# A change to a kernel

A Trainium2 kernel in Tile. Each change is traced through the code before it is run; then its result is given, and at the end why.

## The inputs

From the reference program:

~~~python
D_MODEL = 1024
BATCH = 1
SEQ = 256
DEPTH = 2
GRID_W = 64
CTX_LEN = 256
MIX_WIDTH = D_MODEL
F_WIDTH = D_MODEL // 4
F_GROUPS = 4
F_GROUP_DIM = F_WIDTH // F_GROUPS
ATT_WIDTH = D_MODEL // 2
ATT_HEADS = 4
V_DIM = ATT_WIDTH // ATT_HEADS
QK_DIM = V_DIM // 2
ATT_SCALE = QK_DIM ** -0.5
Q_BLOCK = 128
ROPE_HALF = QK_DIM // 2
ROPE_FREQS = ROPE_HALF // 2
ROPE_BASE = 10000.0
LRU_WIDTH = D_MODEL // 4
LRU_BLOCKS = 4
LRU_BLOCK_DIM = LRU_WIDTH // LRU_BLOCKS
LRU_C = 8.0
CONV_W = 4
CONV_LEFT = (CONV_W - 1) // 2
Q_OFF = F_WIDTH
K_OFF = Q_OFF + ATT_HEADS * 2 * QK_DIM
V_OFF = K_OFF + ATT_HEADS * 2 * QK_DIM
Y_OFF = V_OFF + ATT_WIDTH
R_OFF = Y_OFF + LRU_WIDTH
IN_WIDTH = R_OFF + LRU_WIDTH
N_GROUPS = 4
EXPERTS_PER_GROUP = 8
N_EXPERTS = N_GROUPS * EXPERTS_PER_GROUP
TOP_K = 2
D_EXPERT = D_MODEL // 2
MOE_BLOCK = 256
N_MOD = 6
EPS = 1e-6
kernel_name = 'hybrid_fourier_diffattn_rglru_hmoe_dit'
~~~

The reference program's inputs, by name, type and shape:

~~~text
x: float32 [1, 256, 1024]
c: float32 [1, 1024]
ctx: float32 [1, 256, 1024]
c_ctx: float32 [1024]
w_mod: float32 [2, 1024, 6144]
b_mod: float32 [2, 6144]
norm1_g: float32 [2, 1024]
norm2_g: float32 [2, 1024]
w_in: float32 [2, 1024, 2304]
q_norm_g: float32 [2, 64]
k_norm_g: float32 [2, 64]
lambda_q1: float32 [2, 64]
lambda_k1: float32 [2, 64]
lambda_q2: float32 [2, 64]
lambda_k2: float32 [2, 64]
subln_g: float32 [2, 128]
conv_w: float32 [2, 4, 256]
conv_b: float32 [2, 256]
gate_a_w: float32 [2, 2, 4, 64, 64]
gate_a_b: float32 [2, 2, 256]
gate_x_w: float32 [2, 2, 4, 64, 64]
gate_x_b: float32 [2, 2, 256]
lru_lambda: float32 [2, 2, 256]
w_out: float32 [2, 1024, 1024]
w_group: float32 [2, 1024, 4]
b_group: float32 [2, 4]
w_router: float32 [2, 1024, 32]
b_router: float32 [2, 32]
w1: float32 [2, 32, 1024, 512]
w3: float32 [2, 32, 1024, 512]
w2: float32 [2, 32, 512, 1024]
~~~

## The kernel

This version passes the check below. Parts that the changes do not touch are left out, as marked.

~~~python
import math
from contextlib import ExitStack
import concourse.bass as bass
import concourse.tile as tile
from concourse import mybir
from concourse._compat import with_exitstack
FT = mybir.dt.float32
FR = mybir.dt.float32r
BF = mybir.dt.bfloat16
I32 = mybir.dt.int32
AF = mybir.ActivationFunctionType
OP = mybir.AluOpType
AX = mybir.AxisListType
ET = mybir.EngineType
D = 1024
LAYERS = 2
NE = 32
EPS = 1e-6
CAP = 64
N_S = 22
N_W = 11
RING = 1024
IDENT, SELCOL, IOTA, THR, NEGH, ENDA = 0, 128, 224, 288, 295, 299
UTRI, ONES = 0, 128
DFTD, CT, ST, COS, SIN, ENDB = 0, 256, 768, 1280, 1408, 1536
# ... lines 26 to 53 left out
):
    nc = tc.nc
    dbg = dbg or {}
    V, A, G, PE, SP = nc.vector, nc.scalar, nc.gpsimd, nc.tensor, nc.sync
    pp = ctx.enter_context(tc.tile_pool(name="persist", bufs=1))
    sp = ctx.enter_context(tc.tile_pool(name="slots", bufs=N_S))
    wp = ctx.enter_context(tc.tile_pool(name="work", bufs=N_W))
    tp = ctx.enter_context(tc.tile_pool(name="tiny", bufs=1))
    qp = ctx.enter_context(tc.tile_pool(name="psum", bufs=8, space=bass.MemoryType.PSUM))
    def S(dt=FT):
        return sp.tile([128, 2048], dt, name="s", tag="s")
    def W(dt=FT):
        return wp.tile([128, 512], dt, name="w", tag="w")
    def PS():
        return qp.tile([128, 512], FT, name="ps", tag="ps")
    def tiny(shape, tag, bufs=2, dt=FT):
        return tp.tile(shape, dt, name=tag, tag=tag, bufs=bufs)
    def f(ap):
        return ap.bitcast(FT)
    def v3(ap, b):
        return ap.rearrange("p (a b) -> p a b", b=b)
    def mm(o, l, r, start, stop):
        PE.matmul(o, l, r, start=start, stop=stop)
    def tap(name, ap):
        if name in dbg:
            G.dma_start(dbg[name], ap)
    xres = S(), pp.tile([128, 2 * D], FT, name="xres")
    def xr_(tt, c=slice(0, D)):
        return xres[tt // 2][:, tt % 2 * D + c.start:tt % 2 * D + c.stop]
    ca = pp.tile([128, ENDA], FT, name="ca")
    ch = W()[:, 0:128]
    cv = pp.tile([128, CV_END], FT, name="cv")
# ... lines 86 to 92 left out
    ident = ca[:, IDENT:IDENT + 128]
    negh = ca[:, NEGH:NEGH + 4]
    def cvs(a, n):
        return cv[:, a:a + n]
    def rpow(o, a, n):
        G.tensor_tensor(out=o, in0=a, in1=negh[:, 0:n], op=OP.pow)
# ... lines 99 to 101 left out
    def issue(n):
        while state["issued"] < min(n, len(stream)):
            key, src, kk = stream[state["issued"]]
            t = S()
            dst = t[:, 0:2048].rearrange("p (k f) -> p k f", k=kk)
            for i, one in enumerate(src if isinstance(src, list) else [src]):
                SP.dma_start(dst[:, i * one.shape[1]:(i + 1) * one.shape[1]], one)
            loaded[key] = t
            state["issued"] += 1
    def take(key):
        while key not in loaded:
            issue(state["issued"] + 1)
        t = loaded.pop(key)
        state["used"] += 1
        return t
    def ahead(n):
        issue(min(state["used"] + n, state["lim"]))
    def kp(ap):
        return ap.rearrange("(k p) f -> p k f", p=128)
    def s_mod(l, n):
        for h in range(2):
            stream.append((("mod", l, n, h), kp(w_mod[l, h * 512:(h + 1) * 512, n * 512:(n + 1) * 512]), 4))
    def s_in(l, a, n, name, hs=(0, 1)):
        if n == 512:
            for h in hs:
                stream.append((("in", l, name, h), kp(w_in[l, h * 512:(h + 1) * 512, a:a + 512]), 4))
        else:
            stream.append((("in", l, name, 0), kp(w_in[l, :, a:a + n]), 8))
    def s_out(l):
        for c in range(2):
            cs = slice(c * 512, (c + 1) * 512)
            stream.append((("out", l, c, 0), [kp(w_out[l, 0:256, cs]), kp(w_out[l, 768:1024, cs])], 4))
            stream.append((("out", l, c, 1), kp(w_out[l, 256:768, cs]), 4))
    def s_exp(l, e):
        for h in range(2):
            stream.append((("w1", l, e, h), kp(w1[l, e, h * 512:(h + 1) * 512, :]), 4))
            stream.append((("w3", l, e, h), kp(w3[l, e, h * 512:(h + 1) * 512, :]), 4))
        for h in range(2):
            stream.append((("w2", l, e, h), kp(w2[l, e, h * 256:(h + 1) * 256, :]), 2))
# ... lines 141 to 153 left out
        for _, l, n in plan[name, 0]:
            s_mod(l, n)
    for _, l, n in plan["att", 0]:
# ... lines 157 to 165 left out
        for _, l, n in plan[name, 1]:
            s_mod(l, n)
    for _, l, n in plan["att", 1]:
# ... lines 169 to 174 left out
    A.dma_start(lv[:, 0:512].rearrange("p (l v d) -> p l v d", l=2, v=4),
                lamv[None].to_broadcast([128, 2, 4, 64]))
    bm = pp.tile([128, 512], FT, name="bm")
    A.dma_start(bm, b_rows)
    ps = PS()
    PE.transpose(ps[:, 0:CV_END], ch[0:CV_END, :], ident[0:CV_END, 0:CV_END])
    V.tensor_copy(cv, ps[:, 0:CV_END])
    utri = pp.tile([128, 128], BF, name="utri")
    ones = pp.tile([128, 128], BF, name="ones")
    V.tensor_copy(utri, cu[:, UTRI:UTRI + 128])
    V.tensor_copy(ones, cu[:, ONES:ONES + 128])
    self = pp.tile([128, 3], FR, name="self")
    V.tensor_copy(self[:, 0:2], ca[:, SELCOL:SELCOL + 2])
    V.tensor_copy(self[:, 2:3], cu[:, ONES:ONES + 1])
    cond = pp.tile([128, 8, 32], FT, name="cond")
    V.memset(cond, 0.0)
    A.activation(cond[:, :, 0:2].rearrange("p k c -> p c k"), cvs(CV_C, 16).rearrange("p (c k) -> p c k", c=2), AF.Silu)
    hb = pp.tile([128, 16], FT, name="hb")
    sp4 = pp.tile([128, 8], FT, name="sp4")
    lam = pp.tile([128, 2], FT, name="lam")
    subg = pp.tile([128, 2], FT, name="subg")
    def small_terms():
        V.tensor_scalar(hb, cvs(CV_GA, 16), 0.5, None, op0=OP.mult)
# ... lines 198 to 201 left out
        V.tensor_tensor(out=lb, in0=la, in1=lam8, op=OP.min)
        A.activation(lb, lb, AF.Exp)
        V.tensor_scalar(lc, lb, 2.0, None, op0=OP.add)
# ... lines 205 to 212 left out
        V.tensor_scalar(la, la, 0.0, 4.0, op0=OP.max, op1=OP.mult)
        V.scalar_tensor_tensor(sp4, pol, 8.0, la, op0=OP.mult, op1=OP.add)
# ... lines 215 to 218 left out
        V.reduce_sum(ls, lprv, axis=AX.X)
# ... lines 220 to 227 left out
    ab1 = [pp.tile([128, 2, 8, 2], FT, name=f"ab1_{l}") for l in range(LAYERS)]
    bc = {}
    def bcast(pb, col, parts):
        for j, e in enumerate(parts):
            mm(pb, self[:, col:col + 1].to_broadcast([128, 128]), e, j == 0, j == 1)
    def run(g, n=99):
        for _ in range(n):
            if next(g, run) is run:
                return
    def mod_pe(l, n):
# ... lines 238 to 240 left out
        if n >= 4:
            r = l * 8 + n - 4
            mm(ps[0:32, :], ident[:, r:r + 1].to_broadcast([128, 32]), bm, True, False)
        for k in range(8):
            q = 32 * (k % 4)
# ... lines 246 to 248 left out
        if n < 4:
            e = W()
            A.copy(e, ps)
        else:
            e = W(FR), W(FR)
            A.copy(e[0], ps)
            V.tensor_sub(e[1], ps, f(e[0]))
        yield
        yield from mod_rows(l, n, e, g)
    def mod_chunk(l, n):
        g = mod_pe(l, n)
        run(g, 2)
        return lambda: run(g)
    def mod_vec(l, n):
        t = [take(("mod", l, n, 0)), take(("mod", l, n, 1))]
        g = norm2_row(l, n)
        r = l * 8 + n - 4
        for c in range(2 if l == 0 else 1):
            acc = W()
            V.tensor_scalar(acc, bm, ident[:, r:r + 1], None, op0=OP.mult)
            for k in range(8):
                w = t[k // 4][:, (k % 4) * 512:(k % 4 + 1) * 512]
                V.scalar_tensor_tensor(acc, w, cond[:, k, c:c + 1], acc, op0=OP.mult, op1=OP.add)
                if k % VK == VK - 1:
                    yield
            e = W(FR), W(FR)
            A.copy(e[0], acc)
            yield
            V.tensor_sub(e[1], acc, f(e[0]))
            yield
            pb = PS()
            bcast(pb, 2, e)
            yield
            mod_evac(l, n, c, pb, g)
    def mod_of(spec):
        return mod_pe(*spec[1:]) if spec[0] == 1 else mod_vec(*spec[1:])
    def norm2_row(l, n):
        if n // 2 != 4:
            return None
        g = W()
        A.dma_start(g, norm2_g[l:l + 1, n % 2 * 512:(n % 2 + 1) * 512].to_broadcast([128, 512]))
        return g
    def mod_rows(l, n, e, g):
        if n < 4:
            pc = PS()
            for j in range(4):
                mm(pc[:, 2 * j:2 * j + 96], e[:, j * 128:(j + 1) * 128], ca[:, SELCOL:SELCOL + 96], True, True)
            yield
            which, h = n // 2, n % 2
            dst = ab1[l][:, which, h * 4:(h + 1) * 4, :]
            b = cvs(CV_BM + 16 * l + 8 * which + 4 * h, 4)
            V.tensor_tensor(out=dst, in0=pc[:, 0:8].rearrange("p (a c) -> p a c", c=2),
                            in1=b[:, :, None].to_broadcast([128, 4, 2]), op=OP.add)
            if which == 1:
                g1 = cvs(CV_N1 + 8 * l + 4 * h, 4)
                V.tensor_scalar(dst, dst, 1.0, None, op0=OP.add)
                V.tensor_tensor(out=dst, in0=dst, in1=g1[:, :, None].to_broadcast([128, 4, 2]), op=OP.mult)
            return
        for c in range(2 if l == 0 else 1):
            pb = PS()
            bcast(pb, c, e)
            yield
            mod_evac(l, n, c, pb, g)
            yield
    def mod_evac(l, n, c, src, g):
# ... lines 314 to 323 left out
        else:
            A.copy(dst, src)
    def rstd_of(tts, tag):
        ss = tiny([128, 4], tag + "s", 2)
        rs = tiny([128, 4], tag + "r", 2)
        return ss, rs
    def stats(tt, junk, ss, rs):
        A.activation(junk, xr_(tt), AF.Square, accum_out=ss[:, tt:tt + 1])
        G.tensor_scalar(ss[:, tt:tt + 1], ss[:, tt:tt + 1], 1.0 / D, EPS, op0=OP.mult, op1=OP.add)
        rpow(rs[:, tt:tt + 1], ss[:, tt:tt + 1], 1)
    def norm1(l):
        xn = [S(), S()]
        ss, rs = rstd_of(4, "n1")
        for tt in range(4):
            o = xn[tt // 2][:, (tt % 2) * D:(tt % 2 + 1) * D]
            stats(tt, o, ss, rs)
            V.tensor_scalar(o, xr_(tt), rs[:, tt:tt + 1], None, op0=OP.mult)
        return xn
    def xpose(xn, d):
        ps = PS()
        for tt in range(4):
            a = (tt % 2) * D + d * 128
            PE.transpose(ps[:, tt * 128:(tt + 1) * 128], xn[tt // 2][:, a:a + 128], ident)
        return ps
    def hmake(l, src, d, hh, hl):
        t = W()
        for c in range(2):
            cs = slice((1 - c) * 256, (2 - c) * 256)
            A.activation(t[:, cs], src[:, cs], AF.Identity, bias=ab1[l][:, 0, d, c:c + 1], scale=ab1[l][:, 1, d, c:c + 1])
        o = slice((d % 4) * 512, (d % 4 + 1) * 512)
        V.tensor_copy(hh[d // 4][:, o], t)
        V.tensor_sub(hl[d // 4][:, o], t, f(hh[d // 4][:, o]))
    def split(src, n=512):
        wh, wl = W(FR), W(FR)
        A.copy(wh[:, 0:n], src)
        G.tensor_sub(wl[:, 0:n], src, f(wh[:, 0:n]))
        return wh, wl
    def win(l, name, n, hh, hl, outs):
        per = 4 if n == 512 else 8
        t, ws = [None], {}
        def prep(k):
            if k in ws or k > 7:
                return
            if k % per == 0:
# ... lines 368 to 372 left out
            else:
                w = W(FR)
                ws[k] = w[:, 0:n], w[:, n:2 * n]
                A.copy(ws[k][0], src)
                G.tensor_sub(ws[k][1], src, f(ws[k][0]))
        def step(k, part=None):
            prep(k)
            wh, wl = ws[k]
            a = hh[k // 4][:, (k % 4) * 512:(k % 4 + 1) * 512]
            b = hl[k // 4][:, (k % 4) * 512:(k % 4 + 1) * 512]
            for o, first, i, ts in outs[slice(*part) if part else slice(0, 4)]:
                cs = slice(i * 128, (i + 1) * 128)
                if first:
                    mm(o, wh[:, cs], a[:, ts], k == 0, False)
# ... lines 387 to 394 left out
    def mixer(l):
        last = l == LAYERS - 1
        tok = slice(256, 512) if last else slice(0, 512)
        qts = (2, 3) if last else (0, 1, 2, 3)
        nt = len(qts)
        tw, t0 = nt * 128, qts[0]
        def halves(dt=FT):
            if not last:
                return S(dt), S(dt)
            t = S(dt)
            return t[:, 0:D], t[:, D:2 * D]
        def qsl(ap, tt):
            return v3(ap, tw)[:, :, (tt - t0) * 128:(tt - t0 + 1) * 128]
# ... lines 408 to 411 left out
        def rope_tables(i):
            for j in range(2):
                V.tensor_mul(cg[:, i, j], cb[:, COS + j * 64:COS + (j + 1) * 64], qkg[:, i])
                gsw = qkg[:, i].rearrange("p (h s e) -> p h s e", h=2, s=2)
                sn = cb[:, SIN + j * 64:SIN + (j + 1) * 64].rearrange("p (h s e) -> p h s e", h=2, s=2)
                so = sg[:, i, j].rearrange("p (h s e) -> p h s e", h=2, s=2)
                for s in range(2):
                    V.tensor_mul(so[:, :, s], sn[:, :, s], gsw[:, :, 1 - s])
        xn = norm1(l)
        hh, hl = [S(FR), S(FR)], [S(FR), S(FR)]
        if l == 0:
            px = [xpose(xn, d) for d in range(4)]
            xt = S()
            for d in range(4, 8):
                ps = xpose(xn, d)
                (V.tensor_copy if d % 2 else A.copy)(xt[:, (d - 4) * 512:(d - 3) * 512], ps)
            mod_chunk(0, 2)()
            mod_chunk(0, 0)()
        else:
            px = {d: xpose(xn, d) for d in range(2)}
        py = [PS(), PS()]
        pr = [PS(), PS()]
        pf = [None, None]
        ry = win(l, "ry", 512, hh, hl,
                 [(py[0][:, tok], True, 0, tok), (py[1][:, tok], True, 1, tok),
                  (pr[0], True, 2, slice(0, 512)), (pr[1], True, 3, slice(0, 512))])
        A.dma_start(qkg, qk_g[l:l + 1].to_broadcast([128, 2, 64]))
        ry.prep(0)
        fouts = []
        fw = win(l, "f", 256, hh, hl, fouts)
        for d in range(8):
            hmake(l, px[d] if l or d < 4 else xt[:, (d - 4) * 512:(d - 3) * 512], d, hh, hl)
            if l and d < 6:
                px[d + 2] = xpose(xn, d + 2)
            if d == 0:
                pf = [PS(), PS()]
                fouts += [(pf[j][:, tok], True, j, tok) for j in range(2)]
            fw.prep(d)
            if d == 0:
# ... lines 451 to 469 left out
        def conv(h):
            u = pr[h].rearrange("p (s t) -> p s t", s=2)
            o = xr[:, h * 512:(h + 1) * 512].rearrange("p (s t) -> p s t", s=2)
            cw = CV_CW + 8 * l + h
            V.tensor_scalar(o, u, cvs(cw + 2, 1), cvs(CV_CB + 2 * l + h, 1), op0=OP.mult, op1=OP.add)
            V.scalar_tensor_tensor(o[:, :, 1:], u[:, :, :-1], cvs(cw, 1), o[:, :, 1:], op0=OP.mult, op1=OP.add)
            V.scalar_tensor_tensor(o[:, :, :-1], u[:, :, 1:], cvs(cw + 4, 1), o[:, :, :-1], op0=OP.mult, op1=OP.add)
            V.scalar_tensor_tensor(o[:, :, :-2], u[:, :, 2:], cvs(cw + 6, 1), o[:, :, :-2], op0=OP.mult, op1=OP.add)
        def conv_gelu(h):
            y2 = W()
            A.activation(y2[:, tok], py[h][:, tok], AF.Square)
            conv(h)
            yield
            yo = yg[:, h * 512:(h + 1) * 512]
            V.tensor_scalar(y2[:, tok], y2[:, tok], 0.044715, 1.0, op0=OP.mult, op1=OP.add)
            V.tensor_mul(y2[:, tok], y2[:, tok], py[h][:, tok])
            yield
            A.activation(y2[:, tok], y2[:, tok], AF.Tanh, scale=math.sqrt(2.0 / math.pi))
            yield
            V.scalar_tensor_tensor(yo[:, tok], y2[:, tok], 1.0, py[h][:, tok], op0=OP.add, op1=OP.mult)
        ufz = S()
        uf = ufz[:, 0:512], ufz[:, 512:D]
        for j in range(2):
            A.copy(uf[j][:, tok], pf[j][:, tok])
        lru = {}
        def lru_load(h):
            gw = W()
            A.dma_start(gw.rearrange("p (g d o) -> p g d o", g=2, d=2), gates[l, h])
            lru[h] = gw
        def lru_gates(h, d):
            if d == 0:
                lru[h] = S(), S(), lru[h]
            s1, s2, gw = lru[h]
            la, lg = s1[:, d * 512:(d + 1) * 512], s1[:, 1024 + d * 512:1024 + (d + 1) * 512]
            lq, u = s2[:, d * 512:(d + 1) * 512], s2[:, 1024 + d * 512:1024 + (d + 1) * 512]
            xh = xr[:, h * 512:(h + 1) * 512]
            pa, pi = PS(), PS()
            mm(pa, gw[:, d * 128:(d + 1) * 128], xh, True, True)
            mm(pi, gw[:, 256 + d * 128:256 + (d + 1) * 128], xh, True, True)
            yield
            idx = l * 4 + d * 2 + h
            A.activation(lq, pa, AF.Tanh, bias=hb[:, idx:idx + 1], scale=0.5)
            A.activation(u, pi, AF.Tanh, bias=hb[:, 8 + idx:9 + idx], scale=0.5)
            yield
# ... lines 514 to 521 left out
        def lru_rest(h):
            s1, s2, _ = lru.pop(h)
            A.activation(s2[:, 0:1024], s2[:, 0:1024], AF.Sqrt)
            yield
            V.scalar_tensor_tensor(s1[:, 1024:2048], s2[:, 0:1024], 0.5, s1[:, 1024:2048], op0=OP.mult, op1=OP.mult)
            yield
            fwd, bwd = s2[:, 0:512], s2[:, 512:1024]
            V.tensor_tensor_scan(fwd, s1[:, 0:512], s1[:, 1024:1536], 0.0, op0=OP.mult, op1=OP.add)
            for c0, first in ((512, 0.0), (768, bwd[:, 0:1])):
                c = slice(c0, c0 + 256)
                V.tensor_tensor_scan(s2[:, c][:, ::-1], s1[:, c][:, ::-1], s1[:, 1024 + c0:1280 + c0][:, ::-1], first,
                                     op0=OP.mult, op1=OP.add)
            yield
# ... lines 535 to 540 left out
        def parts_of(i, t):
            o = slice(i * tw, (i + 1) * tw)
            A.copy(mixh[1][:, o], t[:, tok])
            yield
            G.tensor_sub(mixl[1][:, o], t[:, tok], f(mixh[1][:, o]))
        def qk_post(i, tt, ps):
# ... lines 547 to 560 left out
            V.tensor_mul(rs, rs, t)
            V.tensor_tensor(out=v3(kn, 64), in0=pv, in1=rs[:, :, None].to_broadcast([128, 8, 64]), op=OP.mult)
            if tt < 2:
                V.tensor_tensor(out=v3(kn, 64), in0=v3(kn, 64), in1=qkg[:, i][:, None, :].to_broadcast([128, 8, 64]), op=OP.mult)
                o = kn
            else:
                o, t2 = W(), W()
                V.tensor_tensor(out=v3(o, 64), in0=v3(kn, 64), in1=cg[:, i, tt - 2][:, None, :].to_broadcast([128, 8, 64]), op=OP.mult)
                kv = kn.rearrange("p (a h s e) -> p a h s e", a=8, h=2, s=2)
                tv = t2.rearrange("p (a h s e) -> p a h s e", a=8, h=2, s=2)
                sv = sg[:, i, tt - 2].rearrange("p (h s e) -> p h s e", h=2, s=2)
                for s in range(2):
                    V.tensor_tensor(out=tv[:, :, :, s], in0=kv[:, :, :, 1 - s],
                                    in1=sv[:, None, :, s].to_broadcast([128, 8, 2, 16]), op=OP.mult)
                V.tensor_add(o, o, t2)
            yield
            yield
            qk_transpose(i, tt, o)
        def qk_transpose(i, tt, o):
            pt = PS()
            for h in range(4):
                PE.transpose(pt[:, h * 128:(h + 1) * 128], o[:, h * 128:(h + 1) * 128], ident)
            if i == 1:
                A.copy(v3(kt, 512)[:, :, tt * 128:(tt + 1) * 128], v3(pt, 128))
            else:
                for m in range(2):
                    r = slice(64 * m, 64 * m + 64)
                    (A.copy if m else V.tensor_copy)(qsl(qz[m], tt)[r], v3(pt, 128)[r])
        def four_a(tt):
            pz = PS()
            for j in range(2):
                mm(pz[:, j * 256:(j + 1) * 256], uf[j][:, tt * 128:(tt + 1) * 128], cb[:, DFTD:DFTD + 256], True, True)
            yield
            A.copy(zz[:, (tt - t0) * 512:(tt - t0 + 1) * 512], pz)
        active, slow = [], []
        def advance():
            for gs in (active, slow):
                for g in list(gs):
                    if next(g, run) is run:
                        gs.remove(g)
# ... lines 601 to 619 left out
        class Step:
            def __init__(self, qt, h):
                self.qt, self.h, self.nk = qt, h, 256 if qt < 2 else 512
            def scores(self):
                nk, h, qt = self.nk, self.h, self.qt
                q = slice(h * tw + (qt - t0) * 128, h * tw + (qt - t0 + 1) * 128)
                self.ps = []
                self.mx = tiny([128, 2], "mx", 4)
                for m in range(2):
                    ps = PS()
                    mm(ps[:, 0:nk], qz[m][:, q], kt[:, h * 512:h * 512 + nk], True, True)
                    self.ps.append(ps)
                    V.reduce_max(self.mx[:, m:m + 1], ps[:, 0:nk], axis=AX.X)
                V.tensor_scalar(self.mx, self.mx, -0.125, None, op0=OP.mult)
            def exps(self):
                self.p = [W(), W()]
                self.rr = tiny([128, 2], "rr", 4)
                for m in range(2):
                    A.activation(self.p[m][:, 0:self.nk], self.ps[m][:, 0:self.nk], AF.Exp, bias=self.mx[:, m:m + 1],
                                 scale=0.125, accum_out=self.rr[:, m:m + 1])
            def mix(self):
                nk, p, rr, h = self.nk, self.p, self.rr, self.h
                if h == 0:
                    ir[self.qt] = tiny([128, 4], "ir", 4)
                cc = tiny([128, 2], "cc", 4)
                V.reciprocal(cc, rr)
                V.tensor_copy(ir[self.qt][:, h:h + 1], cc[:, 0:1])
                V.scalar_tensor_tensor(cc[:, 1:2], cc[:, 1:2], lam[:, l:l + 1], rr[:, 0:1], op0=OP.mult, op1=OP.mult)
                V.scalar_tensor_tensor(p[0][:, 0:nk], p[1][:, 0:nk], cc[:, 1:2], p[0][:, 0:nk], op0=OP.mult, op1=OP.add)
            def turn(self):
                nk, p = self.nk, self.p
                pt = PS()
                for t in range(nk // 128):
                    PE.transpose(pt[:, t * 128:(t + 1) * 128], p[0][:, t * 128:(t + 1) * 128], ident)
                A.copy(p[1][:, 0:nk], pt[:, 0:nk])
            def av(self):
                h, n = self.h, self.nk // 128
                if h == 0:
                    po[self.qt] = PS()
                for t in range(n):
                    mm(po[self.qt][:, h * 128:(h + 1) * 128], self.p[1][:, t * 128:(t + 1) * 128],
                       vt[:, t * 512 + h * 128:t * 512 + (h + 1) * 128], t == 0, t == n - 1)
        def att_rms(qt):
            p, i = po[qt], ir[qt]
            sq = W()
            A.activation(sq, p, AF.Square)
            ss = tiny([128, 4], "as", 2)
            V.reduce_sum(ss, v3(sq, 128), axis=AX.X)
            V.tensor_mul(ss, ss, i)
            V.tensor_mul(ss, ss, i)
            V.tensor_scalar(ss, ss, 1.0 / 128, EPS, op0=OP.mult, op1=OP.add)
            fs = tiny([128, 4], "af", 2)
            rpow(fs, ss, 4)
            return sq, fs
        def att_norm(qt, sq, fs):
            V.tensor_mul(fs, fs, ir[qt])
            V.tensor_tensor(out=v3(sq, 128), in0=v3(po[qt], 128), in1=fs[:, :, None].to_broadcast([128, 4, 128]), op=OP.mult)
        def att_out(qt, sq):
            pt = PS()
            for h in range(4):
                PE.transpose(pt[:, h * 128:(h + 1) * 128], sq[:, h * 128:(h + 1) * 128], ident)
            t = W()
            A.activation(t, pt, AF.Identity, scale=subg[:, l:l + 1])
            tap(f"att{l}{qt}", t)
            oh, ol = qsl(mixh[0], qt), qsl(mixl[0], qt)
            V.tensor_copy(oh, v3(t, 128))
            G.tensor_sub(ol, v3(t, 128), f(oh))
# ... lines 687 to 694 left out
        qouts, vouts = [], []
        qw, vw = win(l, "q", 512, hh, hl, qouts), win(l, "v", 512, hh, hl, vouts)
        def phase(w, name, start, then=None):
            mods = dict(zip(AT[name][l], plan[name, l]))
# ... lines 699 to 721 left out
            while active:
                advance()
        kw = win(l, "k", 512, hh, hl, kouts)
        kw.prep(0)
        kw.prep(1)
        phase(kw, "k", lambda k: [conv_gelu(k)] if k < 2 else [], qw)
        pq += [PS() for _ in range(nt)]
        qouts += [(pq[i], False, tt, None) for i, tt in enumerate(qts)]
        phase(qw, "q", lambda k: [qk_post(1, k, pk[k])] if k < 4 else [], vw)
        pv_ += [PS() for _ in range(4)]
        vouts += [(pv_[tt], False, tt, None) for tt in range(4)]
        zz = ufz[:, D:2 * D] if last else S()
        phase(vw, "v", lambda k: ([qk_post(0, qts[k], pq[k])] if k < nt else []) +
              ([four_a(qts[k - 8 + nt])] if 8 - nt <= k else []))
        steps[0].mix()
        for tt in range(4):
            (A.copy if tt % 2 else V.tensor_copy)(vt[:, tt * 512:(tt + 1) * 512], pv_[tt])
        tap(f"kt{l}", kt)
        tap(f"qz{l}", qz[0])
        tap(f"vt{l}", vt)
        mixh, mixl = halves(FR), halves(FR)
        todo = [[] for _ in range(n + 1)]
        def at(i, fn, *a):
            todo[i].append(lambda: fn(*a))
        def mods(i):
            g = mod_of(plan["att", l][i])
            next(g)
            ahead(LOOK_ATT)
            yield
            yield from g
# ... lines 752 to 764 left out
        for j in range(1, n):
# ... lines 766 to 785 left out
            advance()
        while active or slow:
            advance()
        def ends():
            steps[-2].av()
            steps[-1].turn()
            yield
            steps[-1].av()
            e = att_rms(qts[-1])
            yield
            att_norm(qts[-1], *e)
            yield
            att_out(qts[-1], e[0])
        return mixh, mixl, raw, pre, ends()
    def proj_prep(l, mixh, mixl, raw, pre, ends):
        tts = (2, 3) if l == LAYERS - 1 else (0, 1, 2, 3)
        nt = len(tts)
        r = {"tts": tts, "nt": nt}
        wg = W()
        G.memset(wg[:, 288:352], 0.0)
        A.dma_start(wg[:, 0:288].rearrange("p (k f) -> p k f", f=36), kp(w_gr[l]))
        bg = tiny([128, 36], "bg", 1)
        A.dma_start(bg, b_gr[l:l + 1].to_broadcast([128, 36]))
        s1h, s1l = [], []
        ss = tiny([128, 4, 2], "n2s", 2)
        rs = tiny([128, 4], "n2r", 2)
        def square(i, c):
            j = W()
            A.activation(j, xr_(tts[i], slice(c * 512, (c + 1) * 512)), AF.Square, accum_out=ss[:, i, c:c + 1])
        def gsl(i, c):
            a = (D if tts[i] < 2 else 0) + c * 512
            return slice(a, a + 512)
        def prods(p, i, kk, wh, wl):
            a = slice((kk % 4 * nt + i) * 128, (kk % 4 * nt + i + 1) * 128)
            b = 1 - kk // 4
            mm(p, mixh[b][:, a], wh, kk == 0, False)
            mm(p, mixl[b][:, a], wh, False, False)
            mm(p, mixh[b][:, a], wl, False, kk == 7)
        def src(c, kk):
            return raw[c][kk // 4][:, kk % 4 * 512:(kk % 4 + 1) * 512]
        ws = dict(enumerate(pre))
        pw = [PS() for _ in range(nt)]
        for kk in range(8):
            for j in range(2, min(kk + 3, 8)):
                if j >= kk and j not in ws:
                    ws[j] = split(src(0, j))
            o = slice(kk % 4 * 512, (kk % 4 + 1) * 512)
            if kk % 4 == 0:
                s1h.append(S(FR))
                s1l.append(S(FR))
            A.copy(s1h[kk // 4][:, o], src(1, kk))
            V.tensor_sub(s1l[kk // 4][:, o], src(1, kk), f(s1h[kk // 4][:, o]))
            wh, wl = ws[kk]
            for i in range(nt):
                prods(pw[i], i, kk, wh, wl)
            run(ends, 1)
        for i, tt in enumerate(tts):
            t_ = W()
            V.tensor_tensor(out=t_, in0=pw[i], in1=bc[0][:, gsl(i, 0)], op=OP.mult)
            G.tensor_add(xr_(tt, slice(0, 512)), xr_(tt, slice(0, 512)), t_)
            square(i, 0)
        hh, hl = [], []
        buf = S()
        pl = PS()
        def stage_a(i, p):
            premul(i, 0)
            x = xr_(tts[i], slice(512, D))
            t_ = W()
            V.tensor_tensor(out=t_, in0=p, in1=bc[0][:, gsl(i, 1)], op=OP.mult)
            V.tensor_add(x, x, t_)
            square(i, 1)
        def premul(i, c):
            t = buf[:, i % 2 * D + c * 512:i % 2 * D + (c + 1) * 512]
            V.tensor_mul(t, xr_(tts[i], slice(c * 512, (c + 1) * 512)), bc[2][:, gsl(i, c)])
        def stage_b(i):
            t = buf[:, i % 2 * D:(i % 2 + 1) * D]
            premul(i, 1)
            V.tensor_add(rs[:, i:i + 1], ss[:, i, 0:1], ss[:, i, 1:2])
            V.tensor_scalar(rs[:, i:i + 1], rs[:, i:i + 1], 1.0 / D, EPS, op0=OP.mult, op1=OP.add)
            rpow(rs[:, i:i + 1], rs[:, i:i + 1], 1)
            for c in range(2):
                tc_ = t[:, c * 512:(c + 1) * 512]
                V.scalar_tensor_tensor(tc_, tc_, rs[:, i:i + 1], bc[1][:, gsl(i, c)], op0=OP.mult, op1=OP.add)
        def stage_c(i):
            t = buf[:, i % 2 * D:(i % 2 + 1) * D]
            tT = [W(), W()]
            for b in range(2):
                pt = PS()
                for k in range(4):
                    a = (b * 4 + k) * 128
                    PE.transpose(pt[:, k * 128:(k + 1) * 128], t[:, a:a + 128], ident)
                A.copy(tT[b], pt)
            for k in range(8):
                mm(pl[:, i * 96:(i + 1) * 96], tT[k // 4][:, k % 4 * 128:(k % 4 + 1) * 128], wg[:, k * 36:k * 36 + 96],
                   k == 0, k == 7)
            tap(f"h2_{l}{tts[i]}", t)
        def stage_d(i):
            o = slice(i % 2 * D, (i % 2 + 1) * D)
            if i % 2 == 0:
                hh.append(S(FR))
                hl.append(S(FR))
            A.copy(hh[i // 2][:, o], buf[:, o])
            G.tensor_sub(hl[i // 2][:, o], buf[:, o], f(hh[i // 2][:, o]))
        for i in range(nt):
            p = PS()
            for kk in range(8):
                if i and kk == 6 and i < nt - 1:
                    stage_c(i - 1)
                    stage_d(i - 1)
                o = slice(kk % 4 * 512, (kk % 4 + 1) * 512)
                prods(p, i, kk, s1h[kk // 4][:, o], s1l[kk // 4][:, o])
            if i == nt - 1:
# ... lines 898 to 903 left out
        stage_d(nt - 1)
        r["hh"], r["hl"] = hh, hl
        scr, sat = [W()], [0]
        def scratch(*shape):
            n = math.prod(shape)
            if sat[0] + n > 512:
                scr.append(W())
                sat[0] = 0
            v = scr[-1][:, sat[0]:sat[0] + n]
            sat[0] += n
            if len(shape) == 3:
                return v.rearrange("p (a b c) -> p a b c", a=shape[0], b=shape[1])
            return v.rearrange("p (a b) -> p a b", a=shape[0]) if len(shape) == 2 else v
        lg = scratch(nt, 36)
        V.tensor_tensor(out=lg, in0=pl[:, 0:nt * 96].rearrange("p (t f) -> p t f", f=96)[:, :, 0:36],
                        in1=bg[:, None, :].to_broadcast([128, nt, 36]), op=OP.add)
        gl = lg[:, :, 0:4]
        c1 = [scratch(nt) for i in range(8)]
        def b3(a, n):
            return a[:, :, None].to_broadcast([128, nt, n])
        t4 = ca[:, IOTA:IOTA + 4][:, ::-1][:, None, :].to_broadcast([128, nt, 4])
        t32 = ca[:, IOTA:IOTA + 32][:, ::-1][:, None, :].to_broadcast([128, nt, 32])
        g4 = scratch(nt, 4)
        g5 = scratch(nt, 4)
        V.reduce_max(c1[0], gl, axis=AX.X)
        V.tensor_tensor(out=g4, in0=gl, in1=b3(c1[0], 4), op=OP.is_equal)
        V.tensor_tensor(out=g4, in0=g4, in1=t4, op=OP.mult)
        V.reduce_max(c1[1], g4, axis=AX.X)
        V.tensor_tensor(out=g4, in0=g4, in1=b3(c1[1], 4), op=OP.is_equal)
        V.tensor_scalar(g4, g4, 1e30, -1e30, op0=OP.mult, op1=OP.add)
        em = scratch(nt, 32)
        V.tensor_tensor(out=em.rearrange("p t (g e) -> p t g e", g=4), in0=lg[:, :, 4:36].rearrange("p t (g e) -> p t g e", g=4),
                        in1=g4[:, :, :, None].to_broadcast([128, nt, 4, 8]), op=OP.add)
        oh = [scratch(nt, 32) for i in range(2)]
        for i in range(2):
            m = c1[2 + i]
            V.reduce_max(m, em, axis=AX.X)
            V.tensor_tensor(out=oh[i], in0=em, in1=b3(m, 32), op=OP.is_equal)
            V.tensor_tensor(out=oh[i], in0=oh[i], in1=t32, op=OP.mult)
            V.reduce_max(c1[4], oh[i], axis=AX.X)
            V.tensor_tensor(out=oh[i], in0=oh[i], in1=b3(c1[4], 32), op=OP.is_equal)
            if i == 0:
                V.scalar_tensor_tensor(em, oh[0], -2e30, em, op0=OP.mult, op1=OP.add)
        mb = wp.tile([128, nt, 32], BF, name="w", tag="w")
# ... lines 948 to 959 left out
        V.scalar_tensor_tensor(rm3[:, :, :, 2], prv[:, :, :, 0], 1.0, mbv[:, :, :, 0], op0=OP.add, op1=OP.mult)
        wt = tiny([128, nt, 32], "wt", 1)
        wb = tiny([128, nt, 32, 3], "wb", 1, BF)
        nbi = tiny([1, 32], "nbi", 1, I32)
        def late():
# ... lines 965 to 970 left out
            nb = scratch(32, 7)[0:1]
            V.tensor_tensor(out=nb, in0=cnt[:, :, None].to_broadcast([1, 32, 7]),
                            in1=ca[0:1, THR:THR + 7][:, None, :].to_broadcast([1, 32, 7]), op=OP.is_gt)
            nbs = scratch(32)[0:1]
            V.reduce_sum(nbs, nb, axis=AX.X)
# ... lines 976 to 981 left out
            V.tensor_mul(c1[7], c1[6], c1[5])
            V.tensor_tensor(out=wt, in0=oh[0], in1=b3(c1[6], 32), op=OP.mult)
            V.tensor_tensor(out=em, in0=oh[1], in1=b3(c1[7], 32), op=OP.mult)
            V.tensor_add(wt, wt, em)
            V.tensor_copy(em, wt)
            for i in range(3):
                V.tensor_copy(wb[:, :, :, i], em)
                if i < 2:
                    V.tensor_tensor(out=em, in0=em, in1=wb[:, :, :, i], op=OP.subtract)
            tap(f"wt{l}", wt)
        r.update(rm3=rm3, wt=wt, wb=wb, nbi=nbi, late=late)
        return r
    def moe(l, r, n_exp=NE):
        tts, nt, hh, hl = r["tts"], r["nt"], r["hh"], r["hl"]
        g2 = bc[3]
        iota = ca[:, IOTA:IOTA + 64]
        def hsl(t, i, d):
            return t[i // 2][:, (i % 2) * D + d * 128:(i % 2) * D + (d + 1) * 128]
        ohs, xts, wss, ots = {}, {}, {}, {}
        def onehot(g):
            o = tp.tile([128, 4, 2, 3, 64], FR, name="oh", tag="oh", bufs=1)
            for i in range(nt):
                V.tensor_tensor(
                    out=o[:, i].rearrange("p a b s -> p (a b) s"),
                    in0=iota[:, None, :].to_broadcast([128, 6, 64]),
                    in1=r["rm3"][:, i, 2 * g:2 * g + 2, :].rearrange("p a b -> p (a b)")[:, :, None].to_broadcast([128, 6, 64]),
                    op=OP.is_equal)
            ohs[g] = o
        def gather(g):
            o = ohs[g]
            xt = S()
            for dd in range(4):
                ps = PS()
                for j in range(2):
                    d = 2 * dd + j
                    n = 0
                    for i in range(nt):
                        for t in (hh, hl):
                            mm(ps[:, j * 256:(j + 1) * 256], hsl(t, i, d), o[:, i, :, 0:2].rearrange("p a b s -> p a (b s)"),
                               n == 0, n == 2 * nt - 1)
                            n += 1
                (V.tensor_copy if dd % 2 else A.copy)(xt[:, dd * 512:(dd + 1) * 512], ps)
            xts[g] = xt
            slot_weights(g)
        def slot_weights(g):
            o = ohs[g]
            ob = wp.tile([128, 4, 256], BF, name="w", tag="w")
            for i in range(nt):
                A.copy(ob[:, i].rearrange("p (a s) -> p a s", a=2), f(o[:, i, :, 0:2].rearrange("p a b s -> p a (b s)")))
            pw = PS()
            for pr in range(2):
# ... lines 1033 to 1037 left out
            for q in range(2):
                rr = slice(64 * q, 64 * q + 64)
                V.reduce_sum(ws[rr, :], pw[rr, 0:16].rearrange("p (a b) -> p a b", b=8)[:, :, 3 * q:3 * q + 3], axis=AX.X)
            wss[g] = ws
        def onehot_t(p):
            o = ohs[p // 2]
            res = []
            for q in range(2):
                pt = PS()
                for i in range(nt):
                    src = o[:, i, p % 2].rearrange("p b s -> p (b s)")[:, 64 * q:64 * q + 128]
                    PE.transpose(pt[:, i * 128:(i + 1) * 128], f(src), ident)
                t = W(FR)
                (V.tensor_copy if q else A.copy)(t[:, 0:nt * 128], pt[:, 0:nt * 128])
                res.append(t)
            ots[p] = res
        def up(e, xcol, wa, wb_, ps):
            a = 64 * (e % 2)
            for k in range(8):
                s = slice((k % 4) * 512, (k % 4 + 1) * 512)
                mm(ps[a:a + 64, :], xcol(k), wa[k // 4][:, s], k == 0, k == 7)
                mm(ps[64 - a:128 - a, :], xcol(k), wb_[k // 4][:, s], k == 0, k == 7)
            return ps
        def act(e, ps, ws, sh):
            a = 64 * (e % 2)
            A.activation(sh[a:a + 64, :], ps[a:a + 64, :], AF.Silu)
            V.scalar_tensor_tensor(sh[a:a + 64, :], sh[a:a + 64, :], ws, ps[64 - a:128 - a, :], op0=OP.mult, op1=OP.mult)
        def hid_t(e, sh, pt):
            a = 64 * (e % 2)
            for k in range(4):
                PE.transpose(pt[:, k * 64:(k + 1) * 64], sh[a:a + 64, k * 128:(k + 1) * 128], ident[a:a + 64, a:a + 64])
            ht = tiny([128, 256], "ht", 1)
            A.copy(ht, pt[:, 0:256])
            return ht
        def down(ht, wd, o0, o1):
            for k in range(4):
                for h, o in enumerate((o0, o1)):
                    s = (k % 2) * 1024 + h * 512
                    mm(o, ht[:, k * 64:(k + 1) * 64], wd[k // 2][:, s:s + 512], k == 0, k == 3)
        def parts(ps):
            yh, yl = W(FR), W(FR)
            A.copy(yh, ps)
            V.tensor_sub(yl, ps, f(yh))
            return yh, yl
        def combine(ot, ys, end=False):
            for n in range(2 * nt):
                h, i = (n % 2, n // 2) if end else (n // nt, n % nt)
                tt = tts[i]
                ps = PS()
                for j, y in enumerate(ys[h]):
                    mm(ps, ot[h][:, i * 128:(i + 1) * 128], y, j == 0, j == 1)
                c = slice(h * 512, (h + 1) * 512)
                gg = (D if tt < 2 else 0) + h * 512
                t = W()
                V.tensor_tensor(out=t, in0=ps, in1=g2[:, gg:gg + 512], op=OP.mult)
                (V if end and h else G).tensor_add(xr_(tt, c), xr_(tt, c), t)
                if end and h and l == LAYERS - 1:
                    SP.dma_start(out[i * 128:(i + 1) * 128], xr_(tt))
        def overflow(e, wa, wb_, wd):
            v = nc.values_load(r["nbi"][0:1, e:e + 1], min_val=0, max_val=nt * 128 // CAP - 1)
            with tc.If(v > 0):
                rc = tiny([128, 4], "rc", 1)
                V.tensor_copy(rc[:, 0:nt], r["rm3"][:, :, e // 2, e % 2])
                with tc.For_i(0, v, 1):
                    o, ot, y0, y1 = [W(FR) for _ in range(4)]
                    s0, s1 = W(), W()
                    pa, pb, pd = PS(), PS(), PS()
                    V.tensor_scalar(rc[:, 0:nt], rc[:, 0:nt], -float(CAP), None, op0=OP.add)
                    for i in range(nt):
                        V.tensor_tensor(out=o[:, i * 128:(i + 1) * 128].rearrange("p (b s) -> p b s", b=2),
                                        in0=iota[:, None, :].to_broadcast([128, 2, 64]),
                                        in1=rc[:, i:i + 1][:, :, None].to_broadcast([128, 2, 64]), op=OP.is_equal)
                    n = 0
                    for i in range(nt):
                        for t in (hh, hl):
                            for h in range(2):
                                c = (i % 2) * D + h * 512
                                mm((pa, pd)[h], o[:, i * 128:(i + 1) * 128], t[i // 2][:, c:c + 512],
                                   n == 0, n == 2 * nt - 1)
                            n += 1
                    A.copy(s0[0:64, :], pa[0:64, :])
                    V.tensor_copy(s0[64:128, :], pd[64:128, :])
                    for i in range(nt):
                        PE.transpose(pb[:, i * 128:(i + 1) * 128], f(o[:, i * 128:(i + 1) * 128]), ident)
                    for k in range(4):
                        PE.transpose(pd[:, k * 128:(k + 1) * 128], s0[:, k * 128:(k + 1) * 128], ident)
                    A.copy(s1, pd)
                    V.tensor_copy(ot[:, 0:nt * 128], pb[:, 0:nt * 128])
                    up(0, lambda k: s1[:, (k % 4) * 128 + (k // 4) * 64:(k % 4) * 128 + (k // 4 + 1) * 64], wa, wb_, pa)
                    A.activation(s0[0:64, :], pa[0:64, :], AF.Silu)
                    V.tensor_mul(s0[0:64, :], s0[0:64, :], pa[64:128, :])
                    for k in range(4):
                        PE.transpose(pb[:, k * 64:(k + 1) * 64], s0[0:64, k * 128:(k + 1) * 128], ident[0:64, 0:64])
                    A.copy(s1[:, 0:256], pb[:, 0:256])
                    down(s1, wd, pa[0:64, :], pa[64:128, :])
                    for h, y in enumerate((y0, y1)):
                        a = 64 * h
                        A.copy(y[a:a + 64, :], pa[a:a + 64, :])
                        V.tensor_sub(y[64 - a:128 - a, :], pa[a:a + 64, :], f(y[a:a + 64, :]))
                    for n in range(2 * nt):
                        h, i = n // nt, n % nt
                        tt, p, t = tts[i], (pb, pd, pa)[n % 3], (s0, s1)[n % 2]
                        mm(p, ot[:, i * 128:(i + 1) * 128], (y0, y1)[h], True, True)
                        c = slice(h * 512, (h + 1) * 512)
                        gg = (D if tt < 2 else 0) + h * 512
                        V.scalar_tensor_tensor(t, p, r["wt"][:, i, e:e + 1], g2[:, gg:gg + 512], op0=OP.mult, op1=OP.mult)
                        (V if n >= 2 * nt - 2 or n == nt else G).tensor_add(xr_(tt, c), xr_(tt, c), t)
        onehot(0)
        r["late"]()
        gather(0)
        prev = None
        for p in range(n_exp // 2):
            sh = W()
            for q in range(2):
                e = 2 * p + q
                g = e // 4
                wt_ = {}
                for key in ("w1", "w3", "w1", "w3", "w2", "w2"):
                    h = len(wt_.get(key, []))
                    wt_.setdefault(key, []).append(take((key, l, e, h)))
                xt = xts[g]
                ph = up(e, lambda k: xt[:, k * 256 + (e % 4) * 64:k * 256 + (e % 4 + 1) * 64], wt_["w1"], wt_["w3"], PS())
                a = 64 * (e % 2)
                act(e, ph, wss[g][a:a + 64, (e % 4) // 2:(e % 4) // 2 + 1], sh)
                if q == 0:
                    if prev is not None:
                        combine(*prev)
                    if e % 4 == 2:
                        onehot_t(p)
                        if e + 2 < n_exp:
                            onehot(g + 1)
                else:
                    px, py = PS(), PS()
                    down(ht, wd, px[0:64, :], py[64:128, :])
                overflow(e, wt_["w1"], wt_["w3"], wt_["w2"])
                if q:
                    ahead(LOOK[l])
                ht, wd = hid_t(e, sh, PS()), wt_["w2"]
            if p % 2 == 0:
                onehot_t(p)
            elif e + 1 < n_exp:
                gather(g + 1)
            down(ht, wd, px[64:128, :], py[0:64, :])
            ahead(LOOK[l])
            prev = (ots.pop(p), [parts(px), parts(py)])
        combine(*prev, True)
    VK = 2
    LOOK, LOOK_MIX, LOOK_ATT = (12, 15), 5, 5
    FIRST = 12, 15
    AT = {'k': ((3, 4), (3, 5)), 'q': ((4, 5), (4, 5)), 'v': ((4, 6), (4, 6)), 'att': ([3, 7, 8, 9, 10, 12, 13], [1, 1, 2, 3]), 'four': ([4, 6, 6, 7], [2, 4, 3, 3]), 'lru': ([1, 3, 5, 5, 6, 9], [2, 2, 5, 0, 1, 4])}
    state["lim"] = first_1 + 5
    for l in range(LAYERS):
        bc.clear()
        with tc.manual_schedule():
            mix = mixer(l)
            r = proj_prep(l, *mix)
# ... lines 1194 to 1198 left out
def constants(np):
# ... lines 1200 to 1213 left out
    for g in range(2):
        s = slice(g * 64, g * 64 + 64)
        b[s, DFTD + g * 64:DFTD + g * 64 + 64] = np.cos(ang)
        b[s, DFTD + 128 + g * 64:DFTD + 128 + g * 64 + 64] = np.sin(ang)
# ... lines 1218 to 1223 left out
    for k in range(2):
        tok = k * 128 + i
        for h, pos in enumerate((tok // 64, tok % 64)):
            an = (pos.astype(np.float32)[:, None] * freqs).astype(np.float64)
            for s in range(2):
# ... lines 1229 to 1232 left out
_OUTS = [((256, 1024), "float32")]
def arrays_of(inputs):
# ... lines 1235 to 1244 left out
    gates = np.zeros((2, 2, 128, 2, 2, 128), np.float32)
    for q, name in enumerate(("gate_a_w", "gate_x_w")):
        for b in range(4):
            s = slice(b % 2 * 64, b % 2 * 64 + 64)
            gates[:, b // 2, s, q, :, s] = g[name][:, :, b].transpose(0, 2, 1, 3)
    return {
# ... lines 1251 to 1258 left out
def kernel(**inputs):
# ... lines 1260 to 1264 left out
    for name, a in arrays_of(inputs).items():
        a = np.ascontiguousarray(a)
        arrays[f"in_{name}"] = a
        args.append(nc.dram_tensor(f"in_{name}", a.shape, mybir.dt.from_np(a.dtype), kind="ExternalInput").ap())
    for i, (shape, dtype) in enumerate(_OUTS):
        args.append(nc.dram_tensor(f"out_{i}", shape, mybir.dt.from_np(np.dtype(dtype)), kind="ExternalOutput").ap())
    with tile.TileContext(nc) as tc:
        tile_backbone(tc, *args)
    r = run_bass_kernel_spmd(nc, [arrays], core_ids=[0])
    return r.results[0]["out_0"].reshape(1, 256, 1024)
~~~

## The check

Each version is built for the chip and then run in the instruction-level simulator with its race detector on. The run must end, and the outputs must be finite and agree with the reference within bounds. A version can fail by a data race, a semaphore race, a deadlock, NaN or inf, wrong values, a read of memory that it has not written, or a refusal by the build. The simulator fills memory that was never written with NaN and refuses most reads of bytes that still belong to an earlier tile. Tile gives a tile its slot at its first write; tiles of one tag take their slots in the order in which the code first writes them, while other ready work may be reordered; a deadlock over slots is found when the kernel is built.

## Change 1, to the kernel above

~~~diff
--- before.py
+++ after.py
@@ -1093,55 +1093,58 @@
                 (V if end and h else G).tensor_add(xr_(tt, c), xr_(tt, c), t)
                 if end and h and l == LAYERS - 1:
                     SP.dma_start(out[i * 128:(i + 1) * 128], xr_(tt))
+        def block(e, rc, wa, wb_, wd, tiles):
+            o, ot, y0, y1, s0, s1, pa, pb, pd = tiles
+            V.tensor_scalar(rc[:, 0:nt], rc[:, 0:nt], -float(CAP), None, op0=OP.add)
+            for i in range(nt):
+                V.tensor_tensor(out=o[:, i * 128:(i + 1) * 128].rearrange("p (b s) -> p b s", b=2),
+                                in0=iota[:, None, :].to_broadcast([128, 2, 64]),
+                                in1=rc[:, i:i + 1][:, :, None].to_broadcast([128, 2, 64]), op=OP.is_equal)
+            n = 0
+            for i in range(nt):
+                for t in (hh, hl):
+                    for h in range(2):
+                        c = (i % 2) * D + h * 512
+                        mm((pa, pd)[h], o[:, i * 128:(i + 1) * 128], t[i // 2][:, c:c + 512],
+                           n == 0, n == 2 * nt - 1)
+                    n += 1
+            A.copy(s0[0:64, :], pa[0:64, :])
+            V.tensor_copy(s0[64:128, :], pd[64:128, :])
+            for i in range(nt):
+                PE.transpose(pb[:, i * 128:(i + 1) * 128], f(o[:, i * 128:(i + 1) * 128]), ident)
+            for k in range(4):
+                PE.transpose(pd[:, k * 128:(k + 1) * 128], s0[:, k * 128:(k + 1) * 128], ident)
+            A.copy(s1, pd)
+            V.tensor_copy(ot[:, 0:nt * 128], pb[:, 0:nt * 128])
+            up(0, lambda k: s1[:, (k % 4) * 128 + (k // 4) * 64:(k % 4) * 128 + (k // 4 + 1) * 64], wa, wb_, pa)
+            A.activation(s0[0:64, :], pa[0:64, :], AF.Silu)
+            V.tensor_mul(s0[0:64, :], s0[0:64, :], pa[64:128, :])
+            for k in range(4):
+                PE.transpose(pb[:, k * 64:(k + 1) * 64], s0[0:64, k * 128:(k + 1) * 128], ident[0:64, 0:64])
+            A.copy(s1[:, 0:256], pb[:, 0:256])
+            down(s1, wd, pa[0:64, :], pa[64:128, :])
+            for h, y in enumerate((y0, y1)):
+                a = 64 * h
+                A.copy(y[a:a + 64, :], pa[a:a + 64, :])
+                V.tensor_sub(y[64 - a:128 - a, :], pa[a:a + 64, :], f(y[a:a + 64, :]))
+            for n in range(2 * nt):
+                h, i = n // nt, n % nt
+                tt, p, t = tts[i], (pb, pd, pa)[n % 3], (s0, s1)[n % 2]
+                mm(p, ot[:, i * 128:(i + 1) * 128], (y0, y1)[h], True, True)
+                c = slice(h * 512, (h + 1) * 512)
+                gg = (D if tt < 2 else 0) + h * 512
+                V.scalar_tensor_tensor(t, p, r["wt"][:, i, e:e + 1], g2[:, gg:gg + 512], op0=OP.mult, op1=OP.mult)
+                (V if n >= 2 * nt - 2 or n == nt else G).tensor_add(xr_(tt, c), xr_(tt, c), t)
         def overflow(e, wa, wb_, wd):
             v = nc.values_load(r["nbi"][0:1, e:e + 1], min_val=0, max_val=nt * 128 // CAP - 1)
             with tc.If(v > 0):
                 rc = tiny([128, 4], "rc", 1)
                 V.tensor_copy(rc[:, 0:nt], r["rm3"][:, :, e // 2, e % 2])
-                with tc.For_i(0, v, 1):
-                    o, ot, y0, y1 = [W(FR) for _ in range(4)]
-                    s0, s1 = W(), W()
-                    pa, pb, pd = PS(), PS(), PS()
-                    V.tensor_scalar(rc[:, 0:nt], rc[:, 0:nt], -float(CAP), None, op0=OP.add)
-                    for i in range(nt):
-                        V.tensor_tensor(out=o[:, i * 128:(i + 1) * 128].rearrange("p (b s) -> p b s", b=2),
-                                        in0=iota[:, None, :].to_broadcast([128, 2, 64]),
-                                        in1=rc[:, i:i + 1][:, :, None].to_broadcast([128, 2, 64]), op=OP.is_equal)
-                    n = 0
-                    for i in range(nt):
-                        for t in (hh, hl):
-                            for h in range(2):
-                                c = (i % 2) * D + h * 512
-                                mm((pa, pd)[h], o[:, i * 128:(i + 1) * 128], t[i // 2][:, c:c + 512],
-                                   n == 0, n == 2 * nt - 1)
-                            n += 1
-                    A.copy(s0[0:64, :], pa[0:64, :])
-                    V.tensor_copy(s0[64:128, :], pd[64:128, :])
-                    for i in range(nt):
-                        PE.transpose(pb[:, i * 128:(i + 1) * 128], f(o[:, i * 128:(i + 1) * 128]), ident)
-                    for k in range(4):
-                        PE.transpose(pd[:, k * 128:(k + 1) * 128], s0[:, k * 128:(k + 1) * 128], ident)
-                    A.copy(s1, pd)
-                    V.tensor_copy(ot[:, 0:nt * 128], pb[:, 0:nt * 128])
-                    up(0, lambda k: s1[:, (k % 4) * 128 + (k // 4) * 64:(k % 4) * 128 + (k // 4 + 1) * 64], wa, wb_, pa)
-                    A.activation(s0[0:64, :], pa[0:64, :], AF.Silu)
-                    V.tensor_mul(s0[0:64, :], s0[0:64, :], pa[64:128, :])
-                    for k in range(4):
-                        PE.transpose(pb[:, k * 64:(k + 1) * 64], s0[0:64, k * 128:(k + 1) * 128], ident[0:64, 0:64])
-                    A.copy(s1[:, 0:256], pb[:, 0:256])
-                    down(s1, wd, pa[0:64, :], pa[64:128, :])
-                    for h, y in enumerate((y0, y1)):
-                        a = 64 * h
-                        A.copy(y[a:a + 64, :], pa[a:a + 64, :])
-                        V.tensor_sub(y[64 - a:128 - a, :], pa[a:a + 64, :], f(y[a:a + 64, :]))
-                    for n in range(2 * nt):
-                        h, i = n // nt, n % nt
-                        tt, p, t = tts[i], (pb, pd, pa)[n % 3], (s0, s1)[n % 2]
-                        mm(p, ot[:, i * 128:(i + 1) * 128], (y0, y1)[h], True, True)
-                        c = slice(h * 512, (h + 1) * 512)
-                        gg = (D if tt < 2 else 0) + h * 512
-                        V.scalar_tensor_tensor(t, p, r["wt"][:, i, e:e + 1], g2[:, gg:gg + 512], op0=OP.mult, op1=OP.mult)
-                        (V if n >= 2 * nt - 2 or n == nt else G).tensor_add(xr_(tt, c), xr_(tt, c), t)
+                tiles = [W(FR) for _ in range(4)] + [W(), W()] + [PS() for _ in range(3)]
+                block(e, rc, wa, wb_, wd, tiles)
+                with tc.If(v > 1):
+                    with tc.For_i(1, v, 1):
+                        block(e, rc, wa, wb_, wd, tiles)
         onehot(0)
         r["late"]()
         gather(0)
~~~

### Trace

1. The diff, in order.
 - Hunk A adds `def block(e, rc, wa, wb_, wd, tiles)`. It unpacks nine tiles `o, ot, y0, y1, s0, s1, pa, pb, pd` and holds the old loop body: three PSUM tiles of tag "ps", six work tiles of tag "w", `rc`, `r["wt"]`, `g2`, `xr_`.
 - Hunk B removes that body and its tile calls from `with tc.For_i(0, v, 1)`.
 - Hunk C adds `tiles = [W(FR) for _ in range(4)] + [W(), W()] + [PS() for _ in range(3)]` under `tc.If(v > 0)`, one straight call of `block`, and then `tc.If(v > 1)` around `tc.For_i(1, v, 1)` with a second call on the same tiles.
 - No pool size, tag or shape changes.

2. Names in `block`. The list has 4 + 2 + 3 = 9 entries in the order FR, FR, FR, FR, FT, FT, ps, ps, ps. The unpacking gives `o, ot, y0, y1` the FR tiles, `s0, s1` the FT tiles, and `pa, pb, pd` the PSUM tiles. The removed text had the same dtypes and the same order: `o, ot, y0, y1 = [W(FR) ...]`, `s0, s1 = W(), W()`, `pa, pb, pd = PS(), PS(), PS()`. `nt, hh, hl, iota, tts, g2, r, l` come from `moe`, and `up`, `down` are defined above. `up` runs its lambda at once, so the captured `s1` is the block's own. No name is lost.

3. Trip counts. `v` is the count of extra 64-slot blocks.
 - v = 0: the outer If skips everything, as before.
 - v = 1: one straight block, inner If skipped. The old loop ran i = 0 only: one block.
 - v = 2: straight block, then `For_i(1, 2, 1)` runs i = 1. Two in total.
 - v = 7 (maximum in layer 0, 4·128/64 − 1): one, then i = 1..6, seven in total. Layer 1 has a maximum of 3: one plus i = 1, 2.
 The index is unused by the body, so a start of 1 shifts nothing. The counts agree.

4. Slot numbers per block. `rc` is copied from `rm3` once, before both calls. `V.tensor_scalar(rc..., -float(CAP), None, op0=OP.add)` is the first line of `block`. A token with position 70 has rc = 6 in the straight block and matches iota 6. One with position 130 has 66 there, no match; in the first loop trip it has 2 and matches. Trip i subtracts 64 once more, giving −64(i+1) in all, as in the old trip i. Is the loop's `rc` the one left by the straight block? It is the same tile, written and read on V, and Tile follows the read-after-write, which the old loop also relied on from outside it.

5. Who writes the bytes that the loop reads, now that the tiles live outside? Layer 0, nt = 4: `o` gets columns 0..511 through four is_equal writes before the matmuls. Layer 1, nt = 2: 256 columns are written, and the reads stop at i = 1, so 0..255. `ot[:, 0:nt * 128]` likewise. `pa` and `pd` are opened with `n == 0` as start over all 128 rows and 512 columns. `s0` rows 0..63 come from `pa`, 64..127 from `pd`, before the transposes. `s1` is copied whole from `pd`. `y0` has rows 0..63 and then 64..127; `y1` has 64..127 and then 0..63. Each loop trip rewrites all of it before reading, so the first block's leavings are never used as data.

6. Two spots read only part of a rewritten bank: `pb[:, 0:256]` after the hidden transposes (4 × 64 columns, all written) and `pb[:, 0:nt * 128]` after nt transposes. Both are covered.

7. PSUM accumulation on the reused banks. The block ends with `mm(p, ..., True, True)` into `pb, pd, pa` in turn; the next block begins `pa` with start. The Trainium skill's PSUM page says a start matmul clears the written bits over its bank and quadrants, so the old sum is overwritten rather than added. Inside, `up` opens `ps[0:64]` and `ps[64:128]` with k == 0: different quadrants, whose groups that page calls independent. `down` likewise interleaves `pa[0:64]` and `pa[64:128]`. Stale bits do not reach a sum.

8. Overlap between the straight block and the loop. The last lines of the straight block at nt = 4 are n = 0..7: `p` = pb, pd, pa, pb, pd, pa, pb, pd; `t` = s0, s1 alternately; V adds at n = 4, 6, 7, G elsewhere. Can the loop's first matmul into `pa` pass the V read of `pa` at n = 5? It is a write after a read of one tile, which Tile tracks at its accesses. `s0` is read by G at n = 2 and rewritten by V at n = 4: one tile again, tracked. The loop's `A.copy(s0[0:64, :], pa[0:64, :])` after V's add of `s0` at n = 6 is the same kind. An If is also scheduled as a discrete unit, so the inner If's work does not mix with the lines before it.

9. Overlap between loop trips. Previously tiles were made in the loop; now one set made outside it serves the straight block and every trip. Suspicion: trip 2's PE write of `pa` meets trip 1's V read of `pa` at n = 5, an order that textual dependences do not show. The default back edge is drain, all-engine barrier, semaphore reset, barrier, branch; `tc.For_i(1, v, 1)` asks for no staggered form. The read is finished before trip 2 starts. `xr_` and `rc` were already carried across that edge.

10. Slots. The If holds six "w" tiles of 11 and three "ps" of 8, the same numbers as the old loop body held. The lifetime now ends after the inner If, but nothing between the two calls asks for another W or PS. Outstanding at the call for q = 0: `sh`, and `prev`'s four part tiles are consumed by `combine` first; the two `ots` tiles of `onehot_t(p)` may be live. At q = 1: `sh`, two `ots` tiles when they exist. 3 + 6 = 9 of 11, plus `ob` or `wg` only if still held; `wss` tiles lie in lines left out. The sum is unchanged from the old text, because the old six were live at that same place. PSUM at q = 1: `px, py` plus three, 5 of 8. First writes keep their order: o, pa, pd, s0, pb, s1, ot, y0, y1. No new wait cycle appears.

11. Does a path skip a first write? If `v > 0` fails, neither the writes nor the readers run. If only `v > 1` fails, the tiles were already first written by the straight block. The tiles are not read after the outer If, so their release follows in the same unit. A release that had accessors inside a skipped inner If is the one new shape: an outer-If tile last touched in a nested If and loop. `hh`, `hl` and `xr_` already have accessors inside an If and a loop and are used afterwards, so the form is one Tile has to handle on a path not taken.

12. Semaphores and operands. There is no hand-written wait in either text; Tile generates all of them. Each operand keeps engine and memory: G touches only `xr_` and `t` in SBUF, V takes one PSUM input per instruction (`t, p, ...`), and the transposes read SBUF. `block` emits twice per expert, 64 more copies over two layers; the Trainium skill states no limit on program length that this count meets. `v > 1` is a comparison of the form of `v > 0`, and a loop nested under two Ifs adds no second loop and no new loop register.

13. Weighing. The arithmetic gives the same number of blocks, the same rc sequence and the same sums in the same order. The riskiest new access is the loop's `mm((pa, pd)[h], ...)` on banks carried over from the straight block; it is closed by Tile's tracking of the tile on entry, and the reuse from trip to trip is closed by the drain and barrier at the back edge. What stays open is builder behaviour with a nested If whose tiles belong to the outer one. The forecast is a pass.

Verdict before the run: it passes the check (chance of passing: 80 in 100).

### Result

The version passed the check.

## Why change 1 passed

A near version deadlocked:

~~~text
DeadlockException: Deadlock detected!
Tile w_2811 (needed by I-2808, BassTileConditionalBlock from kernel.py::1142) is waiting for a slot of tag 'w' (without tag= or offset=, a tile's tag is its name) of pool 'work' (bufs=11); only 1 of that tag's slots is held (by w_2774), but this control-flow block can't start until as many are free as its body uses.
If the tiles on a line above must be live at the same time, raise bufs= for their tag or give some of them another tag.
  line 1275, in kernel: with tile.TileContext(nc) as tc:
~~~

From that version to this one:

~~~diff
--- before.py
+++ after.py
@@ -1094,8 +1094,6 @@
                 if end and h and l == LAYERS - 1:
                     SP.dma_start(out[i * 128:(i + 1) * 128], xr_(tt))
-        def block(e, rc, wa, wb_, wd):
-            o, ot, y0, y1 = [W(FR) for _ in range(4)]
-            s0, s1 = W(), W()
-            pa, pb, pd = PS(), PS(), PS()
+        def block(e, rc, wa, wb_, wd, tiles):
+            o, ot, y0, y1, s0, s1, pa, pb, pd = tiles
             V.tensor_scalar(rc[:, 0:nt], rc[:, 0:nt], -float(CAP), None, op0=OP.add)
             for i in range(nt):
@@ -1143,8 +1141,9 @@
                 rc = tiny([128, 4], "rc", 1)
                 V.tensor_copy(rc[:, 0:nt], r["rm3"][:, :, e // 2, e % 2])
-                block(e, rc, wa, wb_, wd)
+                tiles = [W(FR) for _ in range(4)] + [W(), W()] + [PS() for _ in range(3)]
+                block(e, rc, wa, wb_, wd, tiles)
                 with tc.If(v > 1):
                     with tc.For_i(1, v, 1):
-                        block(e, rc, wa, wb_, wd)
+                        block(e, rc, wa, wb_, wd, tiles)
         onehot(0)
         r["late"]()
~~~

The place most likely to break was the slot demand of the outer conditional. Its body calls `block` twice, and tag "w" has `N_W = 11` slots.

The line that keeps it right is `tiles = [W(FR) for _ in range(4)] + [W(), W()] + [PS() for _ in range(3)]`. It makes one set, which both calls receive through `o, ot, y0, y1, s0, s1, pa, pb, pd = tiles`. The body under `tc.If(v > 0)` then names six "w" tiles and three "ps" tiles.

In the near version each call made its own set: 2 × 6 = 12 "w" tiles and 2 × 3 = 6 "ps" tiles. Its message states the rule: the block "can't start until as many are free as its body uses", with `bufs=11` and one slot held by w_2774. Twelve exceeds the ten free slots; six "ps" tiles fit in eight. That the builder sums both calls, the nested one included, is the likely reading, since six would have fitted in the ten free slots.

Sharing is sound because each block rewrites `o`, `ot`, `s0`, `s1`, `y0`, `y1` and the banks before reading them, and `rc` falls by 64 per block.

On a chip. No chip run of this version is shown, and a pass in the simulator leaves that open.

The trace in hindsight. Step 10 decided it: six "w" tiles of 11 and three "ps" of 8, unchanged from the old body. It did not state the condition that the message gives for this conditional, that the block "can't start until as many are free as its body uses".

Two counts hold on a recount. "3 + 6 = 9 of 11" rightly leaves out the tiles of `parts(px)` of the running pair, which come after `overflow`. Step 12's "64 more copies over two layers" is right: `block` is emitted once more for each of 32 experts in two layers. 

Step 10 rested partly on left-out `wss` lines. The result settles step 13's doubt about a nested If using the outer one's tiles.

To carry over. When a body inside a Tile conditional is emitted twice, count the tiles of each tag over the whole conditional, nested blocks included, against the tag's free slots, and check whether both copies share one set.
